# A change to a kernel

A Trainium2 kernel in raw Bass. Each change is traced through the code before it is run; then its result is given, and at the end why.

## The inputs

From the reference program:

~~~python
D_MODEL = 1024
BATCH = 1
SEQ = 512
DEPTH = 1
DEC_BATCH = 8
DEC_SEQ = 4
PAST_LEN = 2048
PAGE_SIZE = 128
N_HEADS = 8
HEAD_DIM = 64
D_ATTN = N_HEADS * HEAD_DIM
MOBA_BLOCK = 256
MOBA_TOPK = 3
Q_BLOCK = 128
N_GROUPS = 8
D_SGU = 512
GROUP_DIM = D_SGU // N_GROUPS
CHUNK = 128
N_BUCKETS = 32
MAX_DISTANCE = 128
EPS = 1e-6
LN_EPS = 1e-5
SPLIT_POINTS = (D_ATTN, 2 * D_ATTN, 3 * D_ATTN, 4 * D_ATTN, 4 * D_ATTN + D_SGU, 4 * D_ATTN + 2 * D_SGU, 4 * D_ATTN + 3 * D_SGU, 4 * D_ATTN + 3 * D_SGU + D_MODEL)
D_IN_PROJ = 4 * D_ATTN + 3 * D_SGU + 2 * D_MODEL
kernel_name = 'hybrid_moba_gmlp_decode_step'
_drawn_inputs = setup_inputs
def setup_inputs(seed: int = 0) -> dict:
    key = jax.random.key(seed)
    ks = jax.random.split(key, 18)
    n_pages = PAST_LEN // PAGE_SIZE
    n_used = DEC_BATCH * n_pages
    n_phys = (5 * n_used) // 4
    nrm = jax.random.normal
    f32 = jnp.float32
    x_prompt = nrm(ks[0], (BATCH, SEQ, D_MODEL), f32)
    x_sample = nrm(ks[1], (DEC_BATCH, DEC_SEQ, D_MODEL), f32)
    cache_k = nrm(ks[2], (DEPTH, n_phys, PAGE_SIZE, N_HEADS, HEAD_DIM), f32)
    cache_v = nrm(ks[3], (DEPTH, n_phys, PAGE_SIZE, N_HEADS, HEAD_DIM), f32)
    page_table = jax.random.permutation(ks[4], n_phys)[:n_used].reshape(DEC_BATCH, n_pages).astype(jnp.int32)
    rel_bias = 0.5 * nrm(ks[5], (N_BUCKETS, N_HEADS), f32)
    norm_g = 1.0 + 0.1 * nrm(ks[6], (DEPTH, D_MODEL), f32)
    w_in = nrm(ks[7], (DEPTH, D_MODEL, D_IN_PROJ), f32) * D_MODEL ** -0.5
    sgu_ln_g = 1.0 + 0.1 * nrm(ks[8], (DEPTH, D_SGU), f32)
    sgu_ln_b = 0.02 * nrm(ks[9], (DEPTH, D_SGU), f32)
    w_s = nrm(ks[10], (DEPTH, N_GROUPS, CHUNK, CHUNK), f32) * CHUNK ** -0.5
    b_s = 1.0 + 0.1 * nrm(ks[11], (DEPTH, N_GROUPS, CHUNK), f32)
    w_pa = nrm(ks[12], (DEPTH, D_ATTN, D_MODEL), f32) * D_ATTN ** -0.5
    w_pb = nrm(ks[13], (DEPTH, D_SGU, D_MODEL), f32) * D_SGU ** -0.5
    w_o = nrm(ks[14], (DEPTH, D_MODEL, D_MODEL), f32) * D_MODEL ** -0.5
    final_norm_g = 1.0 + 0.1 * nrm(ks[15], (D_MODEL,), f32)
    return {'x_prompt': x_prompt, 'x_sample': x_sample, 'cache_k': cache_k, 'cache_v': cache_v,
            'page_table': page_table, 'rel_bias': rel_bias, 'norm_g': norm_g, 'w_in': w_in,
            'sgu_ln_g': sgu_ln_g, 'sgu_ln_b': sgu_ln_b, 'w_s': w_s, 'b_s': b_s,
            'w_pa': w_pa, 'w_pb': w_pb, 'w_o': w_o, 'final_norm_g': final_norm_g}
def setup_inputs(seed=0):
    import zlib
    import numpy as np
    out = dict(_drawn_inputs(seed))
    spreads = {}
    factors = {'cache_k': 3.185, 'cache_v': 2.94, 'sgu_ln_b': 2.893, 'b_s': 2.74}
    for name, (base, spread) in spreads.items():
        noise = np.random.default_rng([zlib.crc32(name.encode()), seed]).standard_normal(out[name].shape)
        drawn = base * np.exp(spread * noise) if base else spread * noise
        out[name] = jnp.asarray(drawn.astype(out[name].dtype))
    for name, factor in factors.items():
        out[name] = (out[name] * factor).astype(out[name].dtype)
    return out
~~~

## The kernel

This version passes the check below. Parts that the changes do not touch are left out, as marked.

~~~python
import math
from contextlib import ExitStack
import numpy as np
import concourse.bass as bass
from concourse import mybir
F32 = mybir.dt.float32
F32R = mybir.dt.float32r
I32 = mybir.dt.int32
ALU = mybir.AluOpType
ACT = mybir.ActivationFunctionType
AX = mybir.AxisListType
P = 128
DM = 1024
SEQ = 512
NB = 8
# ... lines 16 to 26 left out
NPG = PAST // PG
PAGES = NB * NPG
# ... lines 29 to 34 left out
NEG = -1e30
GELU_C = math.sqrt(2.0 / math.pi)
GELU_S = math.sqrt(0.044715)
VLEN = 384
KR = 4
VR_ = 4
KB = 8
N_QKV = 12
T_GA, T_GMA, T_GV, T_GU, T_GB, T_GMB, T_PB, T_PA, T_WO = 12, 16, 24, 28, 32, 36, 44, 48, 52
COLUMN = (list(range(0, 12)) + list(range(12, 16)) + list(range(28, 36)) + list(range(20, 24))
          + list(range(16, 20)) + list(range(24, 28)) + list(range(36, 44)))
N_TILES = 60
# ... lines 47 to 52 stand in the diff
PLACE = [0 if q % 2 == 0 and q <= 24 or q == 28 else 1 if q <= 9 else 2 if q <= 23 else 3 + (q - 25) % 4 for q in range(32)]
BLOCKS = [(c, ys) for c in range(PAIRS) for ys in ((0, 1), (2,), (3,))]
def block_at(t):
    if t % 16 in (5, 10, 15) and 5 <= t < 16 * PAIRS:
        return 3 * (t // 16) + t % 16 // 5 - 1
    return None
def parts(i):
    ys = BLOCKS[i][1]
    starts = [0, P] if len(ys) == 2 else [0]
    return [(x, y, o, (y + 1) * P) for x, (y, o) in enumerate(zip(ys, starts))], sum(y + 1 for y in ys) * P
def parts_before(i):
    return sum(2 * len(ys) for _, ys in BLOCKS[:i])
# ... lines 65 to 104 left out
        i[:, I_ELOC + t * 32:I_ELOC + (t + 1) * 32] = onehot([t - j for _ in range(NB) for j in range(TD)])
    i[:, I_EVEC:I_EVEC + VLEN] = onehot([u - P for u in range(VLEN)])
    i[:, I_VMASK:I_VMASK + VLEN] = np.where(np.arange(VLEN) < P, NEG, 0.0)
    s = np.zeros((P, T_COLS), np.float32)
    s[:, T_TRIL:T_TRIL + P] = row <= col
    s[:, T_REP:T_REP + 32] = row == np.arange(32)[None, :] % TD
    s[0:32, T_DIAG:T_DIAG + 32] = np.arange(32)[:, None] // TD == np.arange(32)[None, :] // TD
    return c, i, s
def matmuls_before(n):
    if n <= T_PB:
        return 2 * n
# ... lines 116 to 121 stand in the diff
    same = [p for p in range(q) if PLACE[p] == PLACE[q]]
    return PLACE[q], len(same) + 1, same[-1] if same else None
# ... lines 124 to 130 stand in the diff
def exp_step(b):
    return 16 * b + 20 if b < NB - 1 else 130
def probs_step(b):
    return 16 * b + 22 if b < NB - 1 else 132
def sum_step(b):
    return 16 * b + 24 if b < NB - 1 else 135
def scale_step(b):
# ... lines 138 to 143 stand in the diff
            return b
    return None
LAST = [4, 0, 1, 2, 3]
def mix_tile(n):
    return (n - T_PB) % 4
def unit_of(u):
    n, w = T_PA + u // 4, u % 4
    return (n, w % 2, w // 2) if n == T_WO - 1 else (n, w // 2, w % 2)
def mix_column(t, x):
    return 4 * (t // 2) + 2 * x + t % 2
def build(nc, x_p, x_s, cache_k, cache_v, page_table, rel_bias, norm_g, w_in, ln_g, ln_b, w_s, b_s, w_pa, w_pb,
          w_o, fin_g, cst, ini, sgc, y_p, y_s, k_p, v_p, k_s, v_s, sgu_s):
    with ExitStack() as ctx:
# ... lines 157 to 164 left out
        def sem(name):
            return ctx.enter_context(nc.semaphore(name))
# ... lines 167 to 176 left out
        KRAW = sb("KRAW", [P, KR, DA])
# ... lines 178 to 191 left out
        PTB = sb("PTB", [1, PAGES], I32)
# ... lines 193 to 282 left out
        x_ld = [sem(f"x_ld{r}") for r in range(5)]
        id_ld, cst_ld, ini_ld, pt_ld, g_ld, w0_ld = (sem(n) for n in ("id_ld", "cst_ld", "ini_ld", "pt_ld", "g_ld", "w0_ld"))
        gbc_pe, gbc_ok = sem("gbc_pe"), sem("gbc_ok")
        w_ld = [sem("w_ld0"), sem("w_ld1")]
        k_ld = [sem(f"k_ld{i}") for i in range(KR)]
        v_ld = [sem(f"v_ld{i}") for i in range(6)]
        zero_ok, ss_ok, ms_ok, rstd_ok, xn_ok = sem("zero_ok"), sem("ss_ok"), sem("ms_ok"), sem("rstd_ok"), sem("xn_ok")
        xt_pe, xt_hi, xt_lo = sem("xt_pe"), sem("xt_hi"), sem("xt_lo")
        tb_ok, tab_pe, tab_ok, vec_st, tph_ld = sem("tb_ok"), sem("tab_pe"), sem("tab_ok"), sem("vec_st"), sem("tph_ld")
        w_hi, w_lo, pj = sem("w_hi"), sem("w_lo"), sem("pj")
        pj_ev = [sem("pj_ev0"), sem("pj_ev1")]
        mb_ev = [sem(f"mb_ev{i}") for i in range(4)]
        rows_pe, rs_ev, rs_st, qc_ok = sem("rows_pe"), sem("rs_ev"), sem("rs_st"), sem("qc_ok")
        loc_pe, loc_ok, lmx_pe, lmx_ok = sem("loc_pe"), sem("loc_ok"), sem("lmx_pe"), sem("lmx_ok")
        kt_ok, sc_pe, qr_pe, qr_ok, qw_ok, bw_ok = sem("kt_ok"), sem("sc_pe"), sem("qr_pe"), sem("qr_ok"), sem("qw_ok"), sem("bw_ok")
        r_ok, gm_pe, gm_ev, eb_ok, ex_ok = sem("r_ok"), sem("gm_pe"), sem("gm_ev"), sem("eb_ok"), sem("ex_ok")
        pt_pe, pt_ok, pl_ok, lm_pe, rl_ok = sem("pt_pe"), sem("pt_ok"), sem("pl_ok"), sem("lm_pe"), sem("rl_ok")
        pv_pe, lv_pe, ots_ok, ot_pe, ot_ev = sem("pv_pe"), sem("lv_pe"), sem("ots_ok"), sem("ot_pe"), sem("ot_ev")
        ps_pe, pm_ok, ae_ok, ap_ok, at_pe = sem("ps_pe"), sem("pm_ok"), sem("ae_ok"), sem("ap_ok"), sem("at_pe")
        a0_ok, a1_ok, av_pe, av_ev = sem("a0_ok"), sem("a1_ok"), sem("av_pe"), sem("av_ev")
        tg_ok, ge_act, ge_dve, ug_ok = sem("tg_ok"), sem("ge_act"), sem("ge_dve"), sem("ug_ok")
        sgw_ld, ln_ld, bs_ld = sem("sgw_ld"), sem("ln_ld"), sem("bs_ld")
        wst_pe, wst_ok, wsb_pe, wsb_ok = sem("wst_pe"), sem("wst_ok"), sem("wsb_pe"), sem("wsb_ok")
        vr_pe, vr_ev, var_ok, vrs_ok, vn_ok, sgu_st = (sem(n) for n in ("vr_pe", "vr_ev", "var_ok", "vrs_ok", "vn_ok", "sgu_st"))
        z_pe, z_ev, yb_ok, ybh_ok, ybl_ok = sem("z_pe"), sem("z_ev"), sem("yb_ok"), sem("ybh_ok"), sem("ybl_ok")
        yah_ok, yal_ok = sem("yah_ok"), sem("yal_ok")
        mix_ok, mx_hi, mx_lo = sem("mix_ok"), sem("mx_hi"), sem("mx_lo")
        fx_ld, fg_ld, h_ok, fsa_ok, fma_ok, fss_ok, fms_ok, frs_ok, fg_ok, fya_ok, fy_ok, y_st = (sem(n) for n in (
            "fx_ld", "fg_ld", "h_ok", "fsa_ok", "fma_ok", "fss_ok", "fms_ok", "frs_ok", "fg_ok", "fya_ok", "fy_ok", "y_st"))
        ya_st = sem("ya_st")
        wt_pe, op_pe, so_pe, ps_ok, sr_pe = sem("wt_pe"), sem("op_pe"), sem("so_pe"), sem("ps_ok"), sem("sr_pe")
        wo_ld = [sem(f"wo_ld{i}") for i in range(4)]
        dchain = sem("dchain")
# ... lines 316 to 318 left out
        def w_need(m):
            return sum(32 if T_PB <= 2 * i < T_WO else 16 for i in range(m % 2, m + 1, 2))
        block = ctx.enter_context(nc.Block())
        @block.sync
        def _(sp):
            def load_w(m):
                if m < T_WO // 2 + 2:
                    wait(sp, w_lo, 2 * m - 2)
                slot = m % 2
                if 2 * m >= T_WO:
                    cb, kh = (m - T_WO // 2) // 2, m % 2
                    sp.dma_start(WO[m - T_WO // 2][:], w_o[0, kh * 512:(kh + 1) * 512, cb * 512:(cb + 1) * 512].rearrange("(k p) n -> p k n", p=P)
                                 ).then_inc(wo_ld[m - T_WO // 2], 16)
                elif 2 * m >= T_PB:
                    src = w_pb if 2 * m < T_PA else w_pa
                    for x in range(2):
                        c = m % 2 * 4 * P + x * 2 * P
                        sp.dma_start(WRAW[:, slot, 4 * x:4 * x + 4, :],
                                     src[0, :, c:c + 2 * P].rearrange("(k p) n -> p k n", p=P)).then_inc(w_ld[slot], 16)
                else:
                    c = COLUMN[2 * m] * P
                    sp.dma_start(WRAW[:, slot], w_in[0, :, c:c + 2 * P].rearrange("(k p) n -> p k n", p=P)).then_inc(w_ld[slot], 16)
# ... lines 341 to 352 left out
            load_w(1)
# ... lines 354 to 360 left out
            def load_k(i):
                if i % 4 == 0:
                    sp.load(k_regs, PTB[0:1, first_of(i // 4):first_of(i // 4) + 7:2])
                wait(sp, kt_ok, i - KR + 1)
                page = sp.snap(k_regs[i % 4], min_val=0, max_val=cache_k.shape[1] - 1)
                sp.dma_start(KRAW[:, i % KR, :], cache_k[0, bass.ds(page, 1)].rearrange("a p h d -> (a p) (h d)")).then_inc(k_ld[i % KR], 16)
            def load_v(q):
                place, _, prior = value_place(q)
                sp.load(v_regs, PTB[0:1, first_of(q):first_of(q) + 7:2])
                if prior is not None:
# ... lines 371 to 378 left out
                    sp.wait_ge(sgu_st, 16)
                for j in range(4):
                    page = sp.snap(v_regs[j], min_val=0, max_val=cache_v.shape[1] - 1)
                    sp.dma_start(VP[place][j:P:4], cache_v[0, bass.ds(page, 1)].rearrange("a (b t) h d -> (a t) b (h d)", b=4)
                                 ).then_inc(v_ld[place], 16)
            for m in range(2, 8):
                load_w(m)
                if m == 3:
                    sp.wait_ge(pt_ld, 16)
                    for i in range(KR):
                        load_k(i)
# ... lines 390 to 399 stand in the diff
                if t == 134:
                    sp.wait_ge(pj, matmuls_before(T_PB))
                    for r in range(4):
                        sp.dma_start(FX[r][:], x_p[0, r * P:(r + 1) * P, :]).then_inc(fx_ld, 16)
                if t == 72:
                    sp.wait_ge(av_ev, len(BLOCKS))
                    sp.dma_start(SGC[:], sgc).then_inc(sgw_ld, 16)
                    sp.dma_start(WSR[:], w_s[0].rearrange("g t s -> t g s")).then_inc(sgw_ld, 16)
                    sp.dma_start(LNG[:], bass.AP(ln_g.tensor, ln_g.offset, [[0, P], [1, DA]])).then_inc(ln_ld, 16)
                    sp.dma_start(LNB[:], bass.AP(ln_b.tensor, ln_b.offset, [[0, P], [1, DA]])).then_inc(ln_ld, 16)
                if t == 92:
# ... lines 411 to 413 left out
            for m in range(26, N_TILES // 2):
                if m == 28:
                    sp.wait_ge(yal_ok, 2)
                load_w(m)
                if m == 26:
                    sp.wait_ge(pv_pe, PAGES // 4)
# ... lines 420 to 434 left out
        def _(pe):
            mm = pe.matmul
            def half(n, h, XA=XH, XB=XL):
# ... lines 438 to 441 left out
                for i in range(KC):
                    k = i
                    for w, x in ((WH, XA), (WH, XB), (WL, XA)):
                        last = mm(BK[h][:, 0:HALF], w[:, n % 2, k, :], x[:, k, cols], start=(i == 0 and w is WH and x is XA),
                                  stop=(i == KC - 1 and w is WL))
# ... lines 447 to 449 left out
            def branch(n, x, h, u, XA, XB):
                if u % 4 == 0:
                    pe.wait_ge(w_lo, n + 1)
                if u < 2:
                    pe.wait_ge(pj_ev[u], T_PB)
# ... lines 455 to 460 left out
                for k in range(4):
                    for w, y in ((WH, XA), (WH, XB), (WL, XA)):
                        last = mm(bank[:, 0:HALF], w[:, n % 2, 4 * x + k, :], y[:, k, cols], start=(k == 0 and w is WH and y is XA),
                                  stop=(k == 3 and w is WL))
# ... lines 465 to 467 left out
            def run(g, steps=99):
                for _ in range(steps):
                    if next(g, 0) == 0:
                        break
            def warm(count, bank=0):
                for _ in range(count):
# ... lines 474 to 509 left out
            def early(n, h):
                pe.wait_ge(w_hi, n + 1)
                cols = slice(h * HALF, (h + 1) * HALF)
                for w, x in ((WH, XH), (WL, XH), (WH, XL)):
                    if w is WL:
                        pe.wait_ge(w_lo, n + 1)
                    if x is XL and n == 0:
                        pe.wait_ge(xt_lo, 10 if h else 6)
                    for k in range(KC):
                        if w is WH and x is XH and n == 0 and k % 4 == 0:
                            pe.wait_ge(xt_hi, (9 if h else 5) + k // 4)
                        last = mm(EARLY[n][h][:, 0:HALF], w[:, n % 2, k, :], x[:, k, cols], start=(k == 0 and w is WH and x is XH),
                                  stop=(k == KC - 1 and x is XL))
                        if k == KC - 1 and x is XL:
# ... lines 524 to 529 left out
            run(early(0, 0))
            first = early(1, 0)
            run(first, 16)
            turn_x(6)
            turn_x(7)
            run(first)
            turn_x(8)
            turn_x(9)
            run(early(0, 1))
            run(early(1, 1))
            for n in range(2, N_QKV):
                first = half(n, 0)
                run(first)
# ... lines 543 to 560 left out
                        for c in range(PAIRS):
                            last = mm(BK[3][32 * c:32 * c + 32, b * 32:(b + 1) * 32], QC[:, b, c, :], KTS[:, c, SEQ:ROWS], start=True, stop=True)
                    last.then_inc(loc_pe, 1)
                if n == N_QKV - 1:
                    pe.wait_ge(loc_ok, 1)
                    pe.wait_ge(qr_ok, 1)
                    mm(BK[2][:, 0:NB], OVER, LMX0[:], start=True, stop=True).then_inc(lmx_pe, 1)
                run(half(n, 1))
            pe.wait_ge(lmx_ok, 1)
            def page_scores(q):
                b, x = q // 4, q % 4
                pe.wait_ge(kt_ok, 4 * q + 4)
                if x == 0:
                    pe.wait_ge(qw_ok, b + 1)
                    wait(pe, pt_ok, b - 1)
                for k in range(4):
                    for c in range(PAIRS):
                        f = 4 * c + k
                        last = mm(SCB[b % 2][32 * c:32 * c + 32, x * P:(x + 1) * P], QW[:, f, :], KT[:, 4 * (q % 2):4 * (q % 2) + 4, 32 * f:32 * f + 32],
                                  start=(k == 0), stop=(k == 3))
                last.then_inc(sc_pe, 1)
            def page_values(q):
                b, x = q // 4, q % 4
                place, loads, _ = value_place(q)
                pe.wait_ge(v_ld[place], 64 * loads)
                if x == 0:
                    wait(pe, ots_ok, b)
                    pe.wait_ge(pt_ok, b + 1)
                for p in range(4):
                    for c in range(PAIRS):
# ... lines 591 to 598 left out
            def gate_sums(b):
                wait(pe, rl_ok, b)
                wait(pe, ot_ev, b - 1)
                pe.wait_ge(r_ok, b + 1)
                mm(BK[3][:, 0:40], OVER, R[:], start=True, stop=True).then_inc(gm_pe, 1)
            def turn_probs(b):
                pe.wait_ge(ex_ok, 2 * b + 1)
# ... lines 606 to 608 left out
            def prob_sums(b):
                pe.wait_ge(gm_ev, b + 1)
                wait(pe, ot_ev, b - 1 if b < NB - 1 else b)
                pe.wait_ge(ex_ok, 2 * b + 2)
# ... lines 613 to 615 left out
            def turn_out(b):
                pe.wait_ge(ots_ok, b + 1)
                pe.wait_ge(gm_ev, min(b + 2, NB))
# ... lines 619 to 670 left out
            def spatial(r):
                pe.wait_ge(vn_ok, r + 1)
                pe.wait_ge(vr_ev, min(r + 4, 5))
                wait(pe, z_ev, r - 1)
                bk = BK[6 + (r + 1) % 2]
                for g in range(NH):
                    e, c = g % 2, g // 2
                    if r < 4:
                        last = mm(bk[e * HD:(e + 1) * HD, c * P:(c + 1) * P], VN[:, r, g * HD:(g + 1) * HD], WST[:, g, :],
                                  start=True, stop=True, skip_group_check=True)
                    else:
                        last = mm(bk[e * HD:(e + 1) * HD, c * 32:c * 32 + 32], VNS[:, g * HD:(g + 1) * HD], WSB[:, g, :],
                                  start=True, stop=True, skip_group_check=True)
                last.then_inc(z_pe, 1)
            def filling():
                for n in range(N_QKV, T_PB):
                    yield from half(n, 0)
                    yield from half(n, 1)
                for n in range(T_PB, T_PA):
                    for x in range(2):
                        for h in range(2):
                            if n == T_PB and x == 0 and h == 0:
                                pe.wait_ge(ybl_ok, 1)
                            yield from branch(n, x, h, 4 * (n - T_PB) + 2 * x + h, YBH, YBL)
                for u in range(16):
                    n, x, h = unit_of(u)
                    if u < 2:
                        pe.wait_ge(yal_ok, PAIRS + u)
# ... lines 699 to 705 stand in the diff
                    page_scores(t // 4 - 1)
                for q in range(PAGES // 4):
                    if t == values_step(q):
                        page_values(q)
                if sample_at(t, gate_step) is not None:
                    gate_sums(sample_at(t, gate_step))
                if sample_at(t, probs_step) is not None:
                    turn_probs(sample_at(t, probs_step))
                if sample_at(t, sum_step) is not None:
                    prob_sums(sample_at(t, sum_step))
                if sample_at(t, out_step_of) is not None:
                    turn_out(sample_at(t, out_step_of))
                if block_at(t - 3) is not None:
                    prompt_turn(block_at(t - 3))
                if block_at(t - 4) is not None:
                    prompt_values(block_at(t - 4))
                if block_at(t) is not None:
                    prompt_scores(block_at(t))
                if t == 87:
                    turn_mixing()
                if t == 89:
# ... lines 727 to 734 stand in the diff
                cb, i = (n - T_WO) // 4, (n - T_WO) % 4 * 2 + kk
                k = MIXED[i]
                for w, x in ((OH, MH), (OH, ML), (OL, MH)):
                    for r in rr:
                        if n == T_WO and w is OH and x is MH:
                            pe.wait_ge(mx_lo, i + 1 if i < 6 else i + 1 + 2 * (r // 2))
                        last = mm(OB[cb][r][:], x[:, k, r * P:(r + 1) * P], w[(n - T_WO) % 4][:, kk, :], start=(i == 0 and w is OH and x is MH),
                                  stop=(i == KC - 1 and w is OL))
                        if i == KC - 1 and w is OL:
                            last.then_inc(op_pe, 1)
                return last
# ... lines 746 to 780 left out
        def _(act):
            def copy(o, i):
                return act.activation(o, i, ACT.Copy)
            def split_hi(n):
                m = n // 2
                if n >= T_WO:
                    x = n - T_WO
                    act.wait_ge(wo_ld[x // 2], 16)
                    if x < 4:
                        act.wait_ge(pj, matmuls_before(min(n - 1, T_WO)))
                    elif x < 7:
                        act.wait_ge(wt_pe, x - 3)
                    else:
                        act.wait_ge(op_pe, 4)
                    copy(OH[x % 4][:], WO[x // 2][:, x % 2:4:2, :]).then_inc(w_hi, 1)
                    return
                if n == 0:
                    act.wait_ge(w0_ld, 16)
                else:
                    act.wait_ge(w_ld[m % 2], w_need(m))
                wait(act, pj, 3 if n == 2 else matmuls_before(n - 1) if n > 1 else 0)
                copy(WH[:, n % 2], WRAW[:, m % 2, :, n % 2 * P:(n % 2 + 1) * P]).then_inc(w_hi, 1)
# ... lines 803 to 820 left out
            split_hi(0)
            x_hi(1)
            x_hi(2)
            split_hi(1)
# ... lines 825 to 828 left out
            for h in range(2):
                for n in range(2):
                    act.wait_ge(pj, 2 * h + n + 1)
                    copy(QT[:, n, h * HALF:(h + 1) * HALF], EARLY[n][h][:, 0:HALF]).then_inc(pj_ev[h], 1)
                    if h == 1:
                        split_hi(n + 2)
            for n in range(2, N_QKV):
# ... lines 836 to 844 left out
                split_hi(n + 2)
            def evict(n, h):
                act.wait_ge(pj, 2 * n + h + 1)
                cols = slice(h * HALF, (h + 1) * HALF)
                src = BK[h][:, 0:HALF]
                if T_GA <= n < T_GMA or T_GB <= n < T_GMB:
                    act.activation((TG if n < T_GMA else TG2)[:, cols], src, ACT.Tanh, scale=0.5).then_inc(tg_ok, 1)
                elif n < T_GV:
                    if n == T_GMA and h == 0:
                        act.wait_ge(rs_st, 16 * 16)
                        act.wait_ge(rs_ev, 8)
                    act.activation(G[:, GMA + n - T_GMA, cols], src, ACT.Tanh, scale=0.5).then_inc(pj_ev[h], 1)
                elif n < T_GU:
                    copy(G[:, GV + n - T_GV, cols], src).then_inc(pj_ev[h], 1)
                elif n < T_GB:
                    copy(G[:, GU + n - T_GU, cols], src).then_inc(pj_ev[h], 1)
                else:
                    j = n - T_GMB
                    if j < 4:
                        act.wait_ge(ug_ok, j + 1)
                    else:
                        act.wait_ge(vr_pe, 5)
                    act.activation(G[:, GMB + j, cols], src, ACT.Tanh, scale=0.5).then_inc(pj_ev[h], 1)
            def gelu_square(g):
                n = T_GV + g
                src = G[:, (GV if g < 4 else GU) + g % 4]
                act.wait_ge(pj_ev[0], n + 1)
                act.wait_ge(pj_ev[1], n + 1)
                wait(act, ge_dve, 2 * g)
                act.activation(TG[:], src, ACT.Square, scale=GELU_S).then_inc(ge_act, 1)
            def gelu_tanh(g):
                act.wait_ge(ge_dve, 2 * g + 1)
                act.activation(TG[:], TG[:], ACT.Tanh, scale=GELU_C).then_inc(ge_act, 1)
            def exponentials(b):
                act.wait_ge(eb_ok, b + 1)
                wait(act, lm_pe, b)
                wait(act, pl_ok, b)
                act.activation(SC[:], SC[:], ACT.Exp, bias=NEGM[:], scale=1.0 / UNIT, accum_out=L2[:, 0:1]).then_inc(ex_ok, 1)
                act.activation(SCL[:], LOCS[:, b, :], ACT.Exp, bias=NEGM[:], scale=1.0 / UNIT, accum_out=L2[:, 1:2]).then_inc(ex_ok, 1)
# ... lines 884 to 902 left out
                n = parts(i)[1]
                act.wait_ge(at_pe, i + 1)
                wait(act, av_pe, i)
                for e in range(2):
                    copy(APT[:, e, 0:n], BK[6 + e][:, 0:n]).then_inc(a0_ok, 1)
            def mix_high(m):
                n, x, h = unit_of(PIECES[m][0])
                j = mix_column(mix_tile(n), x)
                cols = slice(h * HALF, (h + len(PIECES[m])) * HALF)
                act.wait_ge(mix_ok, m + 1)
                if m == 0:
# ... lines 914 to 925 stand in the diff
                    scale_out(sample_at(t, scale_step))
                if block_at(t - 1) is not None:
                    prompt_exp(block_at(t - 1))
                if block_at(t - 3) is not None:
                    prompt_out(block_at(t - 3))
                if sample_at(t, exp_step) is not None:
# ... lines 932 to 941 stand in the diff
                    copy(YBH[:], G[:, GB:GB + 4, :]).then_inc(ybh_ok, 1)
                if 133 <= t < 133 + PAIRS:
                    c = t - 133
                    act.wait_ge(av_ev, len(BLOCKS))
                    act.wait_ge(pj, matmuls_before(T_PB))
                    copy(XH[:, c, 0:SEQ], G[:, GA + c, 0:SEQ]).then_inc(yah_ok, 1)
                if t == 141:
                    act.wait_ge(ot_ev, NB)
                    copy(XH[:, 0:4, SEQ:ROWS], G[:, GA:GA + 4, SEQ:ROWS]).then_inc(yah_ok, 1)
            for n in range(T_PA, T_WO):
                split_hi(n + 1)
# ... lines 953 to 957 left out
            def squares_of(r, cb, made, done, count):
                n = P if r < 4 else NSR
                act.wait_ge(h_ok, made)
                wait(act, done, count)
# ... lines 962 to 967 left out
            for n in range(T_WO + 1, N_TILES):
                split_hi(n)
# ... lines 970 to 985 left out
        def _(dve):
# ... lines 987 to 993 left out
            def split_lo(n):
                dve.wait_ge(w_hi, n + 1)
                if n == T_PB + 2:
                    dve.wait_ge(w_lo, n)
                if n >= T_WO:
                    x = n - T_WO
                    dve.tensor_tensor(OL[x % 4][:], WO[x // 2][:, x % 2:4:2, :], f32(OH[x % 4][:]), ALU.subtract).then_inc(w_lo, 1)
                    return
                dve.tensor_tensor(WL[:, n % 2], WRAW[:, n // 2 % 2, :, n % 2 * P:(n % 2 + 1) * P], f32(WH[:, n % 2]), ALU.subtract).then_inc(w_lo, 1)
# ... lines 1003 to 1041 left out
            split_lo(1)
# ... lines 1043 to 1064 left out
            for n in range(N_QKV):
# ... lines 1066 to 1082 left out
                if n == N_QKV - 1:
                    dve.wait_ge(lmx_pe, 1)
                    dve.tensor_copy(LMX[:], BK[2][:, 0:NB]).then_inc(lmx_ok, 1)
                split_lo(n + 2)
# ... lines 1087 to 1098 left out
            def page_turn(i):
                dve.wait_ge(k_ld[i % KR], 16 * (i // KR + 1))
                wait(dve, sc_pe, (i - KB) // 4 + 1)
                dve.transpose(KT[:, i % KB, :], KRAW[:, i % KR, :]).then_inc(kt_ok, 1)
            def local_turn(b):
                dve.wait_ge(ex_ok, 2 * b + 2)
                wait(dve, lv_pe, b)
                dve.transpose(PLT[:], SCL[:]).then_inc(pl_ok, 1)
            def silu(n, h):
                k = n - T_GA if n < T_GMA else 4 + n - T_GB
                if n == T_GB and h == 0:
                    dve.wait_ge(rs_st, 16 * 16)
                dve.wait_ge(tg_ok, 2 * k + h + 1)
                cols = slice(h * HALF, (h + 1) * HALF)
                g = (GA + n - T_GA) if n < T_GMA else (GB + n - T_GB)
                dve.scalar_tensor_tensor(out=G[:, g, cols], in0=(TG if n < T_GMA else TG2)[:, cols], scalar=1.0, in1=BK[h][:, 0:HALF], op0=ALU.add,
                                         op1=ALU.mult).then_inc(pj_ev[h], 1)
            def gelu_inner(g):
                src = G[:, (GV if g < 4 else GU) + g % 4]
                dve.wait_ge(ge_act, 2 * g + 1)
                dve.scalar_tensor_tensor(out=TG[:], in0=TG[:], scalar=1.0, in1=src, op0=ALU.add, op1=ALU.mult).then_inc(ge_dve, 1)
            def gelu_outer(g):
                src = G[:, (GV if g < 4 else GU) + g % 4]
                dve.wait_ge(ge_act, 2 * g + 2)
                dve.scalar_tensor_tensor(out=src, in0=TG[:], scalar=1.0, in1=src, op0=ALU.add, op1=ALU.mult).then_inc(ge_dve, 1)
            def page_sums(q):
                b, x = q // 4, q % 4 // 2
                dve.wait_ge(sc_pe, q + 1)
                if x == 0:
                    wait(dve, r_ok, b)
                sc = SCB[b % 2][:, 2 * x * P:(2 * x + 2) * P].rearrange("p (s n k) -> p n s k", s=2, n=4)
                summed = dve.tensor_reduce(R[:, 4 * x:4 * x + 4], sc, AX.XY, ALU.add)
                if x == 1:
                    link(summed)
                    last_page = SCB[b % 2][:, 4 * P - 32:4 * P]
                    link(dve.tensor_tensor(last_page, last_page, B15[:], ALU.add))
                peak = dve.tensor_reduce(KP[:, 4 * x:4 * x + 4], sc, AX.XY, ALU.max)
                if x == 1:
                    link(peak)
                    blk, kp = CST[:, C_BLK:C_BLK + 4], KP[:]
                    dve.tensor_tensor(R[:, 8:40].rearrange("p (n j) -> p n j", n=8), bass.AP(blk.tensor, blk.offset, [list(blk.ap[0]), [0, 8], [1, 4]]),
                                      bass.AP(kp.tensor, kp.offset, [list(kp.ap[0]), [1, 8], [0, 4]]), ALU.mult).then_inc(r_ok, 1)
            def choose(b):
                dve.wait_ge(gm_pe, b + 1)
                dve.tensor_copy(GS[:], BK[3][:, 0:40]).then_inc(gm_ev, 1)
                dve.wait_ge(gm_ev, b + 1)
                ga, sel = GS[:, 0:8], SEL[:]
                by_m = bass.AP(ga.tensor, ga.offset, [list(ga.ap[0]), [0, 8], [1, 8]])
                by_n = bass.AP(ga.tensor, ga.offset, [list(ga.ap[0]), [1, 8], [0, 8]])
                dve.tensor_tensor(CM1[:], by_m, by_n, ALU.is_gt)
                link(dve.tensor_tensor(CM2[:], by_m, by_n, ALU.is_equal))
                link(dve.tensor_tensor(CM2[:], CM2[:], TRI, ALU.mult))
                link(dve.tensor_tensor(CM1[:], CM1[:], CM2[:], ALU.add))
# ... lines 1152 to 1162 left out
                last.then_inc(eb_ok, 1)
# ... lines 1164 to 1199 left out
            def prompt_gate(i):
                c, ys = BLOCKS[i]
                dve.wait_ge(av_pe, i + 1)
                if ys[0] == 0:
                    dve.wait_ge(pj_ev[0], T_GA + c + 1)
                    dve.wait_ge(pj_ev[1], T_GA + c + 1)
# ... lines 1206 to 1236 left out
            def spatial(r):
                dve.wait_ge(z_pe, r + 1)
                if r == 0:
                    dve.wait_ge(bs_ld, 32)
                    dve.wait_ge(ug_ok, 4)
                bk = BK[6 + (r + 1) % 2]
                if r < 4:
                    tz, gb = TZ[:, r % 2], G[:, GB:GB + 4, r * P:(r + 1) * P]
                    dve.tensor_tensor(tz, bk[:].rearrange("p (c n) -> p c n", c=PAIRS), BSB[:], ALU.add).then_inc(z_ev, 1)
                else:
                    tz, gb = TZ[:, 0, :, 0:32], G[:, GB:GB + 4, SEQ:ROWS]
                    bsv = BSB[:, :, 0:TD]
                    dve.tensor_tensor(tz.rearrange("p c (b t) -> p c b t", t=TD), bk[:, 0:128].rearrange("p (c b t) -> p c b t", c=PAIRS, t=TD),
                                      bass.AP(bsv.tensor, bsv.offset, [list(bsv.ap[0]), [P, PAIRS], [0, NB], [1, TD]]), ALU.add).then_inc(z_ev, 1)
                dve.wait_ge(z_ev, r + 1)
                dve.scalar_tensor_tensor(out=gb, in0=tz, scalar=0.5, in1=gb, op0=ALU.mult, op1=ALU.mult).then_inc(yb_ok, 1)
            def mixed_b(e):
                n, x, h = T_PB + e // 4, e % 4 // 2, e % 2
                dve.wait_ge(pj, matmuls_before(T_PB) + e + 1)
# ... lines 1256 to 1266 left out
                    dve.scalar_tensor_tensor(out=g, in0=g, scalar=1.0, in1=MB[e % 4][:, 0:HALF], op0=ALU.add, op1=ALU.mult).then_inc(mb_ev[e % 4], 1)
                for e in PIECES[m]:
                    dve.wait_ge(mb_ev[e % 4], 4 + e // 4 + 1)
                n, x, h = unit_of(PIECES[m][0])
                cols = slice(h * HALF, (h + len(PIECES[m])) * HALF)
                g = G[:, GMA + j, cols]
                dve.tensor_tensor(g, g, G[:, GMB + j, cols], ALU.add).then_inc(mix_ok, 1)
            def mix_low(m):
                n, x, h = unit_of(PIECES[m][0])
                j = mix_column(mix_tile(n), x)
                cols = slice(h * HALF, (h + len(PIECES[m])) * HALF)
# ... lines 1278 to 1299 stand in the diff
                    choose(sample_at(t, gate_step))
                if sample_at(t, probs_step) is not None:
                    local_turn(sample_at(t, probs_step))
                if sample_at(t - 1, sum_step) is not None:
                    sums_out(sample_at(t - 1, sum_step))
                if t % 4 == 0 and t > 128:
                    split_lo(T_PB + 2 + (t - 132) // 4)
                if sample_at(t - 1, out_step_of) is not None:
                    sample_out(sample_at(t - 1, out_step_of))
                if t == 142:
                    dve.wait_ge(yah_ok, PAIRS + 1)
# ... lines 1311 to 1320 stand in the diff
                    mask_sample_mixing()
                if t in (91, 93, 95, 97, 99):
# ... lines 1323 to 1330 stand in the diff
                    dve.tensor_tensor(XL[:, c, 0:SEQ], G[:, GA + c, 0:SEQ], f32(XH[:, c, 0:SEQ]), ALU.subtract).then_inc(yal_ok, 1)
                if t >= 129:
                    mixed_b(t - 129)
            mixed_b(15)
            for m in range(10):
                mixed_a(m)
                if m < 6 and m % 2 == 0 or m == 6:
                    split_lo(T_PA + m // 2 + 1)
                if m > 0:
                    mix_low(m - 1)
            mix_low(9)
# ... lines 1342 to 1371 left out
            for n in range(T_WO + 1, N_TILES - 1):
                split_lo(n)
            for r in range(4):
                residual(r, 0)
            split_lo(N_TILES - 1)
# ... lines 1377 to 1398 left out
        def _(pool):
# ... lines 1400 to 1416 left out
            for n in range(4, N_QKV):
# ... lines 1418 to 1423 left out
            def split_lo(n):
                pool.wait_ge(w_hi, n + 1)
                if n == N_QKV + 2:
                    pool.wait_ge(w_lo, n)
                pool.tensor_tensor(WL[:, n % 2], WRAW[:, n // 2 % 2, :, n % 2 * P:(n % 2 + 1) * P], f32(WH[:, n % 2]), ALU.subtract).then_inc(w_lo, 1)
            def gate_product(c):
                pool.wait_ge(pj_ev[0], T_GB + c + 1)
                pool.wait_ge(pj_ev[1], T_GB + c + 1)
                pool.wait_ge(ge_dve, 2 * (4 + c) + 2)
                pool.tensor_tensor(G[:, GB + c], G[:, GB + c], G[:, GU + c], ALU.mult).then_inc(ug_ok, 1)
            def query_rows(b):
                if b == 0:
                    pool.wait_ge(qr_ok, 1)
                    pool.wait_ge(cst_ld, 32)
                wait(pool, sc_pe, 4 * b)
                own = CST[:, C_OWN:C_OWN + 4]
                for x in range(4):
                    q, w = QR[:, x, TD * b:TD * b + TD], QW[:, x, 4 * (x // 2):4 * (x // 2) + TD]
                    last = pool.tensor_tensor(bass.AP(w.tensor, w.offset, [list(w.ap[0]), [4 * 32, 4], [8, 4], [1, TD]]),
                                              bass.AP(q.tensor, q.offset, [list(q.ap[0]), [4 * NSR, 4], [0, 4], [1, TD]]),
                                              bass.AP(own.tensor, own.offset, [list(own.ap[0]), [0, 4], [1, 4], [0, TD]]), ALU.mult)
# ... lines 1445 to 1456 stand in the diff
                    pool.wait_ge(vn_ok, 5)
                    pool.dma_start(sgu_s.rearrange("a b t d -> (a b t) d"), VNS[:]).then_inc(sgu_st, 16)
                if t == 117:
                    pool.wait_ge(ybh_ok, 1)
                    pool.tensor_tensor(YBL[:], G[:, GB:GB + 4, :], f32(YBH[:]), ALU.subtract).then_inc(ybl_ok, 1)
            for i, r in enumerate(LAST):
                n = P if r < 4 else NSR
                pool.wait_ge(fms_ok, i + 1)
                pool.tensor_tensor(RSTD[0:n, r:r + 1], MS[0:n, r:r + 1], NHALF[0:n], ALU.pow).then_inc(frs_ok, 1)
_INS = ["x_prompt", "x_sample", "cache_k", "cache_v", "page_table", "rel_bias", "norm_g", "w_in", "sgu_ln_g", "sgu_ln_b",
        "w_s", "b_s", "w_pa", "w_pb", "w_o", "final_norm_g"]
# ... lines 1468 to 1483 left out
~~~

## The check

Each version is built for the chip and then run in the instruction-level simulator with its race detector on. The run must end, and the outputs must be finite and agree with the reference within bounds. A version can fail by a data race, a semaphore race, a deadlock, NaN or inf, wrong values, a read of memory that it has not written, or a refusal by the build. The simulator fills memory that was never written with NaN and refuses most reads of bytes that still belong to an earlier tile.

## Change 1, to the kernel above

~~~diff
--- before.py
+++ after.py
@@ -47,6 +47,7 @@
 GA, GB, GMA, GU, GV, GMB = 0, 4, 8, 16, 20, 16
 PIECES = [(2 * i, 2 * i + 1) for i in range(6)] + [(12,), (13,), (14,), (15,)]
 MIXED = [0, 2, 1, 3, 4, 6, 5, 7]
+AHEAD = 3
 LAG = 24
 CLOSE = {27: 130, 28: 134, 29: 135, 30: 136, 31: 137}
 STEPS = 144
@@ -116,6 +117,25 @@
     return 2 * T_PB + 4 * min(n - T_PB, 8) + 2 * max(n - T_WO, 0)
 def evictions_before(n):
     return min(n, T_PB) + max(n - T_WO, 0)
+def pieces_at(t):
+    return 4 - t % 2 if t < 64 else 4 + t % 2 if t < PAGES else 4
+def evict_step(n, h):
+    if n < N_QKV:
+        return 0
+    left, t = 16 * (n - N_QKV) + 8 * h + 8, 0
+    while left > 0:
+        left -= pieces_at(t)
+        t += 1
+    return t
+def halves_at(t):
+    return [(n, h) for n in range(N_QKV, T_PB) for h in range(2) if evict_step(n, h) == t]
+def splits_at(t):
+    return [n + 2 for n in range(N_QKV, T_PB) if evict_step(n, 1) == t]
+def tile_at(t, first, count, after):
+    for x in range(count):
+        if evict_step(first + x, 1) + after == t:
+            return x
+    return None
 def values_step(q):
     return CLOSE.get(q, 4 * q + LAG)
 def value_place(q):
@@ -124,7 +144,7 @@
 def first_of(q):
     return 8 * (q // 2) + q % 2
 def load_step(q):
-    first = {1: 8, 11: 64, 25: 113, 26: 115, 27: 117}
+    first = {1: 8, 11: 64, 25: 115, 26: 117, 27: 119}
     return first[q] if q in first else values_step(value_place(q)[2])
 def gate_step(b):
     return 16 * b + 18 if b < NB - 1 else 129
@@ -138,6 +158,8 @@
     return 16 * b + 37 if b < NB - 2 else 131 if b < NB - 1 else 138
 def out_step_of(b):
     return 16 * b + 44 if b < NB - 2 else 132 if b < NB - 1 else 139
+def turned_at(t):
+    return [i for i in ((2 * t, 2 * t + 1) if t < AHEAD else (t + AHEAD,)) if i < PAGES]
 def sample_at(t, step):
     for b in range(NB):
         if step(b) == t:
@@ -390,10 +412,12 @@
                 if m == 4:
                     load_v(0)
             for t in range(STEPS):
-                if t + KR < PAGES:
-                    load_k(t + KR)
-                if t % 8 == 2:
-                    load_w(8 + t // 8)
+                for i in turned_at(t):
+                    if i + KR < PAGES:
+                        load_k(i + KR)
+                for m in range(8, 24):
+                    if evict_step(2 * m - 5, 1) + 2 == t:
+                        load_w(m)
                 for q in range(1, PAGES // 4):
                     if load_step(q) == t:
                         load_v(q)
@@ -699,7 +723,7 @@
                     yield from branch(n, x, h, 16 + u, XH, XL)
             fill = filling()
             for t in range(STEPS):
-                run(fill, 2)
+                run(fill, 2 if t % 2 == 0 or t >= PAGES else 1 if t < 64 else 3)
                 if t == 0:
                     rows(N_QKV - 1)
                 if t % 4 == 0 and 4 <= t <= PAGES:
@@ -727,8 +751,8 @@
                     sample_mixing()
                 if t in (90, 92, 94, 96, 98):
                     turn_gated((t - 90) // 2)
-                if t in (100, 102, 104, 106, 108):
-                    spatial((t - 100) // 2)
+                if t in (104, 106, 108, 110, 112):
+                    spatial((t - 104) // 2)
                 run(fill, 2)
             run(fill, 999)
             def out_step(n, kk, rr):
@@ -914,12 +938,10 @@
                     act.wait_ge(pv_pe, PAGES // 4)
                 copy(MH[:, j, cols], G[:, GMA + j, cols]).then_inc(mx_hi, 1)
             for t in range(STEPS):
-                n = N_QKV + t // 4
-                if t % 4 == 0 and 4 <= t <= 128:
-                    evict(n - 1, 1)
-                    split_hi(n + 1)
-                if t % 4 == 2 and t < 128:
-                    evict(n, 0)
+                for n, h in halves_at(t):
+                    evict(n, h)
+                for n in splits_at(t):
+                    split_hi(n)
                 if t % 4 == 0 and t > 128:
                     split_hi(T_PB + 2 + (t - 132) // 4)
                 if sample_at(t, scale_step) is not None:
@@ -932,10 +954,10 @@
                     exponentials(sample_at(t, exp_step))
                 if sample_at(t, probs_step) is not None:
                     probs_out(sample_at(t, probs_step))
-                if t % 4 == 1 and 53 <= t < 85:
-                    gelu_square((t - 53) // 4)
-                if t % 4 == 3 and 55 <= t < 87:
-                    gelu_tanh((t - 55) // 4)
+                if tile_at(t, T_GV, 8, 1) is not None:
+                    gelu_square(tile_at(t, T_GV, 8, 1))
+                if tile_at(t, T_GV, 8, 2) is not None:
+                    gelu_tanh(tile_at(t, T_GV, 8, 2))
                 if t == 117:
                     act.wait_ge(yb_ok, 5)
                     act.wait_ge(pv_pe, 24)
@@ -1278,22 +1300,19 @@
                 dve.wait_ge(mx_hi, m + 1)
                 dve.tensor_tensor(ML[:, j, cols], G[:, GMA + j, cols], f32(MH[:, j, cols]), ALU.subtract).then_inc(mx_lo, 1)
             for t in range(STEPS):
-                n = N_QKV + t // 4
                 if t == 0:
                     rows_out(N_QKV - 1)
-                if t < PAGES:
-                    page_turn(t)
-                if t % 4 == 0 and 4 <= t <= 128:
-                    if T_GA <= n - 1 < T_GMA or T_GB <= n - 1 < T_GMB:
-                        silu(n - 1, 1)
+                for i in turned_at(t):
+                    page_turn(i)
+                for n, h in halves_at(t):
+                    if T_GA <= n < T_GMA or T_GB <= n < T_GMB:
+                        silu(n, h)
                 if t % 8 == 1 and 9 <= t < PAGES:
                     page_sums(t // 4 - 1)
                 if t == PAGES:
                     page_sums(PAGES // 4 - 1)
                 if block_at(t - 5) is not None:
                     prompt_gate(block_at(t - 5))
-                if t % 4 == 2 and t < 128 and (T_GA <= n < T_GMA or T_GB <= n < T_GMB):
-                    silu(n, 0)
                 if block_at(t - 2) is not None:
                     prompt_norm(block_at(t - 2))
                 if sample_at(t, gate_step) is not None:
@@ -1311,10 +1330,10 @@
                     dve.tensor_tensor(XL[:, 0:4, SEQ:ROWS], G[:, GA:GA + 4, SEQ:ROWS], f32(XH[:, 0:4, SEQ:ROWS]), ALU.subtract).then_inc(yal_ok, 1)
                 if block_at(t) is not None:
                     prompt_max(block_at(t))
-                if t % 4 == 2 and 54 <= t < 86:
-                    gelu_inner((t - 54) // 4)
-                if t % 4 == 0 and 56 <= t < 88:
-                    gelu_outer((t - 56) // 4)
+                if tile_at(t, T_GV, 8, 2) is not None:
+                    gelu_inner(tile_at(t, T_GV, 8, 2))
+                if tile_at(t, T_GV, 8, 3) is not None:
+                    gelu_outer(tile_at(t, T_GV, 8, 3))
                 if t == 88:
                     mask_mixing()
                 if t == 89:
@@ -1323,8 +1342,8 @@
                     norm_rows((t - 91) // 2)
                 if t in (94, 96, 98, 100, 102):
                     norm_scale((t - 94) // 2)
-                if t in (101, 103, 105, 107, 109):
-                    spatial((t - 101) // 2)
+                if t in (105, 107, 109, 111, 113):
+                    spatial((t - 105) // 2)
                 if 133 <= t < 133 + PAIRS:
                     c = t - 133
                     dve.wait_ge(yah_ok, c + 1)
@@ -1445,12 +1464,12 @@
                 last.then_inc(qw_ok, 1)
             query_rows(0)
             for t in range(4, 129):
-                if t % 4 == 0:
-                    split_lo(N_QKV + t // 4 + 1)
+                for n in splits_at(t):
+                    split_lo(n)
                 if t % 16 == 1 and t > 16 and t < 128:
                     query_rows(t // 16)
-                if t % 4 == 1 and 85 <= t < 101:
-                    gate_product((t - 85) // 4)
+                if tile_at(t, T_GB, 4, 1) is not None:
+                    gate_product(tile_at(t, T_GB, 4, 1))
                 if t in (91, 93, 95, 97, 99):
                     inverse_root((t - 91) // 2, var_ok, vrs_ok)
                 if t == 103:
~~~

### Trace

1. Hunks in order.
- Constants: `AHEAD = 3`.
- Helpers: `pieces_at`, `evict_step`, `halves_at`, `splits_at`, `tile_at` map filler pieces to steps.
- `load_step`: value loads 25, 26, 27 move from 113, 115, 117 to 115, 117, 119.
- `turned_at`: page order for KT/KRAW, `kt_ok`, `k_ld`.
- SP loop: `load_k` follows `turned_at`; `load_w(8 + t // 8)` becomes a loop over `range(8, 24)` keyed on `evict_step` (WRAW, `w_ld`).
- PE: filler pieces per step; `spatial` at 104 to 112 (banks 6 and 7, `z_pe`).
- ACT: evictions, splits and gelu steps follow the helpers.
- DVE: page turns, `silu`, gelu steps; `spatial` at 105 to 113.
- Pool: `split_lo` and `gate_product` follow the helpers.

2. Filler count. PE runs `2 if t % 2 == 0 or t >= PAGES else 1 if t < 64 else 3` and then `run(fill, 2)`. That is 4, 3, 4, 3 below 64 and 4, 5 from 64 to 127, which equals `pieces_at`. The sums are 32*7 = 224 by t=64 and 32*9 = 288 more by t=128, total 512 = 32 tiles of 16 pieces. The yield lines in `half` are left out; 16 per tile agrees with the former four steps of 4.
`evict_step(12, 0)`: 4+3+4 = 11 ≥ 8, so 3. `evict_step(12, 1)`: 18 ≥ 16, so 5. Further values of `evict_step(n, 1)`: n=13 gives 9, n=25 gives 64, n=28 gives 75, n=31 gives 86, n=35 gives 100, n=43 gives 128. Each names a step by which PE has issued that half, so the evictions are never asked for ahead of their matmuls.

3. Can the page turns outrun KT or the loads? Step 0 turns 0, 1; step 1 turns 2, 3; step 2 turns 4, 5; step 3 turns 6; step t turns t+3; step 124 turns 127. All 128 come once, in order. At t=5, i=8: `wait(dve, sc_pe, (i - KB) // 4 + 1)` needs 1, raised by `page_scores(0)` at PE t=4, which needs `kt_ok` 4, met by step 1. At t=124, i=127 needs `sc_pe` 30, given by `page_scores(29)` at PE t=120. SP mirrors with `load_k(i + KR)`, waiting `kt_ok` i+1: at t=3 load 10 waits for turn 6 of the same step. Pages 0 to 3 are loaded before the loop, and 4, 5 come at t=0 after turns 0 and 1. No loop forms, and the slot reuse is held by `kt_ok`.

4. Gelu sharing of TG. Squares fall at 61, 65, 69, 73, 76, 80, 83, 87. The tightest pairs, g=3 to g=4 and g=5 to g=6, are one step apart: for the first, `gelu_outer(3)` at DVE 75, `gelu_square(4)` at ACT 76 behind `wait(act, ge_dve, 2 * g)` = 8. Inner(4) at 77 waits `ge_act` 9, tanh at 77 waits `ge_dve` 9, outer at 78 waits `ge_act` 10. Ordered by semaphores each time. `gelu_outer(7)` is at 89; the first GB eviction, (32, 0), is at 88 and uses TG2, not TG.

5. Gate products and overwrites of GU. `gate_product(3)` at Pool 101 waits `pj_ev` for n=35 (step 100) and `ge_dve` 16 (DVE 89). DVE `spatial(0)` at 105 waits `ug_ok` 4, met. `evict(36, 0)` at 102 waits `ug_ok` 1, from Pool 90. `evict(40, 0)` at 116 waits `vr_pe` 5, after the PE step 98 `turn_gated`. PE `spatial(0)` at 104 waits `vn_ok`, whose five scales end at DVE 102. `spatial(4)` on DVE at 113 gives `yb_ok` 5 for ACT at 117.

6. Value loads 25 to 27. The lines with their waits (371 to 378) are mostly left out. `load_v(25)` at SP 115 comes two steps after DVE 113, the same kind of gap as before with 113 against 109 shortened; its reader `page_values(25)` is at 124. If it waits on the spatial work, DVE 113 needs page 116, loaded at SP step 109, so SP is not waiting for itself.

7. Split order. `splits_at(t)` gives 14 at 5 up to 45 at 128. Pool's `range(4, 129)` includes 128, and `if n == N_QKV + 2` still meets 14 first. ACT continues with 46 at 132, 47 at 136, 48 at 140 by `split_hi(T_PB + 2 + (t - 132) // 4)`. Every tile number appears once.

8. Weight loads. Which m did the removed block issue? `if t % 8 == 2: load_w(8 + t // 8)` over 144 steps has t = 2, 10, ..., 130, 138, so m = 8 to 25. The new block, `for m in range(8, 24): if evict_step(2 * m - 5, 1) + 2 == t`, gives m=8 at 2, m=9 at 11, and m=23 at `evict_step(41, 1)` + 2 = 123. It stops at m = 23. After the loop, `for m in range(26, N_TILES // 2)` begins at 26. Are m = 24 and 25 issued anywhere else? The earlier calls are for m up to 7. Lines 411 to 413 are left out under `if t == 92`; they are unchanged, and the kernel before the change already issued 24 and 25 exactly at 130 and 138.

9. Consequence. m=24 and 25 hold tiles 48 to 51, that is T_PA to T_WO-1, the `w_pa` weights. At t=140 ACT runs `split_hi(48)`: `act.wait_ge(w_ld[m % 2], w_need(m))` with m=24. `w_need(24)` sums even i up to 24, with 32 for i=22 and 32 for i=24. The last even load into that slot is m=22, so `w_ld[0]` stays 32 short; later loads, m ≥ 26, take the branch `2 * m >= T_WO` and increment `wo_ld` only. Nothing visible can supply the 32.

10. Does anything free it? SP leaves its loop and `load_w(26)` executes `wait(sp, w_lo, 2 * m - 2)`, that is 50. `w_lo` reaches 48 once tiles 0 to 47 are split; DVE's `split_lo(48)` at t=140 waits `w_hi` 49, which ACT cannot raise. PE's `branch` on tile 48 waits `w_lo` 49. All of these stop for good.

11. Weighing. The rescheduling itself closes at each place tested. The missing loads of m=24 and 25 stop ACT on every schedule at `split_hi(48)`, before any stale weights could be used, because the wait count includes them. Left-out lines could at most hide an earlier fault; none is shown. The forecast is a hang: ACT waits on `w_ld[0]`, and PE, DVE and SP wait behind it.

Verdict before the run: it deadlocks (chance of passing: 3 in 100).

### Result

The version failed with a data race.

~~~text
PsumBankConflict: PSUM bank conflict (core 0): PE WRITE(BK4) and the earlier DVE READ(BK4) both use PSUM bank 4, partitions 0-31, and nothing orders them: the earlier instruction is DVE instruction #388 and engine PE is only synchronized with DVE instructions through #385.
Prior Instruction I-8569 : DVE TensorReduce out=[dt.float32@KP_77_set:[[8, 128], [1, 4]]] in=[dt.float32@BK4_set:[[512, 128], [32, 4], [128, 2], [1, 32]]] op=AluOpType.max axis=AxisListType.XY 
Current Instruction I-4859 :  PE Matmult wait:S[kt_ok]>=76 out=[dt.float32@BK4_set+256:[[512, 32], [1, 128]]] in=[dt.float32@KT_55_set:[[4096, 128], [512, 4], [1, 32]], dt.float32@QW_68_set:[[512, 128], [1, 32]]] start_tensor_calc=True stop_tensor_calc=False tile_size=(128, 32) tile_position=(0, 0) 
  F
~~~

## Trying a fix

The PE write waits `kt_ok` 76 = 4 * 18 + 4 and lands at column 256: `page_scores(18)`, b = 4, x = 2, in BK4. The DVE read is the max reduce into `KP[:, 0:4]` of `page_sums(17)`, at step 73. Before the change, page 75 was turned at step 75, after that read, so the count 76 also covered it. With `(t + AHEAD,)` it is turned at step 72, so 76 no longer covers the read, and only `x == 1` raises `r_ok`. The same gap stands at every q = 4b + 2. A repair must order that write after the reduce; a semaphore on the reduce keeps `AHEAD`, a smaller one would not. Separately, `range(8, 24)` drops loads 24 and 25, as steps 8 to 10 found; that hang must be mended too.

~~~diff
--- before.py
+++ after.py
@@ -333,4 +333,5 @@
             "fx_ld", "fg_ld", "h_ok", "fsa_ok", "fma_ok", "fss_ok", "fms_ok", "frs_ok", "fg_ok", "fya_ok", "fy_ok", "y_st"))
         ya_st = sem("ya_st")
+        pk_ok = sem("pk_ok")
         wt_pe, op_pe, so_pe, ps_ok, sr_pe = sem("wt_pe"), sem("op_pe"), sem("so_pe"), sem("ps_ok"), sem("sr_pe")
         wo_ld = [sem(f"wo_ld{i}") for i in range(4)]
@@ -416,5 +417,5 @@
                     if i + KR < PAGES:
                         load_k(i + KR)
-                for m in range(8, 24):
+                for m in range(8, 26):
                     if evict_step(2 * m - 5, 1) + 2 == t:
                         load_w(m)
@@ -595,4 +596,6 @@
                 b, x = q // 4, q % 4
                 pe.wait_ge(kt_ok, 4 * q + 4)
+                if x == 2:
+                    pe.wait_ge(pk_ok, b + 1)
                 if x == 0:
                     pe.wait_ge(qw_ok, b + 1)
@@ -1156,4 +1159,6 @@
                     link(dve.tensor_tensor(last_page, last_page, B15[:], ALU.add))
                 peak = dve.tensor_reduce(KP[:, 4 * x:4 * x + 4], sc, AX.XY, ALU.max)
+                if x == 0:
+                    peak.then_inc(pk_ok, 1)
                 if x == 1:
                     link(peak)
~~~

The reduce for sample b raises `pk_ok` to b + 1 at DVE step 16b + 9, and PE asks for it at 16b + 12. The reduce needs only `sc_pe` 4b + 2, so no cycle forms. `range(8, 26)` places loads 24 and 25 at steps 130 and 138, as before the change. The new risk is one more semaphore. A left-out wait that leaned on the old page order, or on the old spatial steps, could still fail. Chance of passing: 77 in 100.

The patched version passed the check.

The pass confirms that ordering the x == 2 matmuls after the first-half reduce removes the race; the patched version was not run on a chip. It cures both faults and keeps `AHEAD = 3`; the wait also holds the instructions behind it on PE until the reduce is done. Neither hunk was tested alone. The forecast's "needs only `sc_pe` 4b + 2" is false: `page_sums` at x == 0 also runs `wait(dve, r_ok, b)`, raised earlier on its own queue. The message reports the race only at q = 18; at the other q = 4b + 2, `kt_ok` covers the reduce no more either, but waits in left-out lines may still order it.

## Why change 1 failed

The deciding rule is the message's, and that of the Trainium skill's page on PSUM: a TensorE write and a VectorE read must not meet in one bank × quadrant, disjoint columns included. Before the change only the order of the DVE queue, seen through `kt_ok`, kept them apart.

That page measures `PSUM_COLLISION` and wrong reads, so on a chip the reduce can read wrong values when the two overlap in time (not run).

For the loads, a wait for a count ends only if some instruction supplies it.

The trace in hindsight. Step 3 missed the race. It checked `sc_pe` and `kt_ok` for the slots of KT and KRAW and ended "the slot reuse is held by `kt_ok`", which is so for KRAW; the slots of KT are held by `sc_pe`. It assumed the semaphore protected nothing else. No step set `page_sums` beside `page_scores`, although `SCB[b % 2]` holds the scores of all four `page_scores` calls of a sample and `page_scores` waits at x > 0 only on `kt_ok`. Comparing step 72 with step 73 (`t % 8 == 1`) would have shown the lost order.

Steps 8 to 10 found a real second fault: by the code, ACT would hang at `split_hi(48)`, t = 140 (no run reached it). The patched version issues both loads. Step 11 ranked it first, but the race comes at PE t = 76, long before. Step 11's claim that the rescheduling "closes at each place tested" also misses this bank. Its remark on an earlier fault, "none is shown", is false: `turned_at`, `page_sums` and `page_scores`, which make the race, are all printed.

To carry over. When a change moves a producer earlier on its engine's queue, list the instructions it used to follow, and check whether any consumer of its semaphore relied on it for their completion too, such as reads of a PSUM bank the consumer writes next.
